# Two-layer modulated trunk with retention, short convolution and SwiGLU feed-forward

A Trainium2 kernel in Tile, and a series of changes to it. Each change is traced through the code, then its result is given.

The residual stream stays in SBUF as `x`, sixteen slices of 128 features by 256 tokens, and every block updates it in place. Weights arrive through `nc.sync` DMAs in the order in which they are used; `prepare` splits each half chunk into an F32R `hi` and `lo` pair on the scalar and vector engines, and the tensor engine accumulates their products in eight one-bank PSUM buffers of the tag `bank`. Layer 0 runs retention over eight heads and layer 1 a three-tap convolution, and each is followed by a SwiGLU block in two halves; the modulation columns after layer 0's first scale and shift are computed along the way by `paced` and `needed`. The tensor engine keeps the written order through `tc.manual_schedule`, while semaphores and slot waits come from the tracked reads and writes of each tile. At the end `x` is scaled by `final_gain`, multiplied by the reciprocal root of the mean square, and stored by the nine DMAs of `OUT_SPLIT`.

## The inputs

The reference program's inputs, by name, type and shape:

~~~text
x: float32 [1, 256, 2048]
c: float32 [1, 2048]
positions: int32 [1, 256]
w_mod: float32 [2, 2048, 12288]
b_mod: float32 [2, 12288]
norm1_g: float32 [2, 2048]
norm2_g: float32 [2, 2048]
ret_w_in: float32 [1, 2048, 12288]
ret_w_out: float32 [1, 4096, 2048]
conv_w_in: float32 [1, 2048, 6144]
conv_w: float32 [1, 3, 2048]
conv_w_out: float32 [1, 2048, 2048]
gla_w_in: float32 [0, 2048, 6160]
gla_w_gate_up: float32 [0, 16, 1024]
gla_b_gate: float32 [0, 1024]
gla_w_out: float32 [0, 2048, 2048]
pool_w: float32 [0, 4, 512, 512]
pool_scale: float32 [0, 2048]
ffn_w_in: float32 [2, 2048, 11264]
ffn_w_out: float32 [2, 5632, 2048]
final_g: float32 [2048]
~~~

## The kernel

This version passes the check below.

~~~python
import math
from contextlib import ExitStack
import numpy as np
import concourse.bass as bass
import concourse.tile as tile
from concourse import mybir
from concourse._compat import with_exitstack
F32 = mybir.dt.float32
F32R = mybir.dt.float32r
I32 = mybir.dt.int32
AF = mybir.ActivationFunctionType
ALU = mybir.AluOpType
PSUM = bass.MemoryType.PSUM
P = 128
D = 2048
S = 256
KT = D // P
DEPTH = 2
EPS = 1e-6
HEADS = 8
DK = 256
DV = 512
DFF = 5632
FT = DFF // P
CONV_W = 3
ROPE_BASE = 10000.0
CHUNK = 2048
HALF = 1024
SPANS = (((0, 1), (0, 2)), ((2, 3), (0, 6)), ((0, 1), (2, 10)), ((2, 3), (6, 12)), ((4,), (0, 16)))
HEAD_ORDER = (4, 0, 2, 1, 5, 3, 6, 7)
ROW_STEPS = (1.4, 2.0)
START_RAWS = 4
LEAD = 6
ROOTS_AT, SPREAD_AT = 1, 3
OUT_SPLIT = (
    (0, 2, "vector"), (2, 3, "gpsimd"), (3, 6, "vector"), (6, 7, "gpsimd"), (7, 9, "vector"),
    (9, 11, "gpsimd"), (11, 13, "vector"), (13, 14, "gpsimd"), (14, 16, "vector"),
)
LEAD_RET, LEAD_CONV, LEAD_FFN = 6, 4, 2
AHEAD = 2
MOD_LEAD = 64
MOST = 0.045
MOD_PRIO = -300
STEPS = (8, 8, 20)
RAW_BUFS = 3
PART_BUFS = 4
LEFT, ENDS, EARLIER = 8, 2, 120
Q0, K0, V0, G0 = 0, HEADS * DK, 2 * HEADS * DK, 2 * HEADS * DK + HEADS * DV
SH1, SC1, GT1, SH2, SC2, GT2 = range(6)
class Group:
    def __init__(self, cols, width=P, ks=range(KT)):
        self.items = [c if isinstance(c, tuple) else (c, width) for c in cols]
        self.cols, self.ks = [c for c, _ in self.items], list(ks)
        self.n = sum(w for _, w in self.items) // P
def ret_in_groups():
    qkg, v = [], []
    for h in range(HEADS):
        q = [Q0 + h * DK + i * P for i in range(2)]
        k = [K0 + h * DK + i * P for i in range(2)]
        qkg.append([q, k, [(G0 + h * DV, DV)]])
        v.append(Group([V0 + h * DV], DV))
    done = [0] * HEADS
    spans = []
    for heads, (a, b) in SPANS:
        assert all(done[h] == a for h in heads)
        for h in heads:
            done[h] = b
        spans.append(Group([c for h in heads for part in qkg[h] for c in part], ks=range(a, b)))
    rest = [[Group(c, ks=range(done[h], KT)) for c in qkg[h]] for h in range(HEADS)]
    return spans, list(zip(rest, v))
def led(cols):
    return [Group(cols[:LEAD])] + [Group([c]) for c in cols[LEAD:]]
def out_groups(parts, tail, lead):
    cols = [c * P for c in range(KT)]
    out = []
    for ks in parts:
        led = cols[:lead]
        out.append([Group(led, ks=ks[:-tail])] + [Group([c], ks=ks[-tail:]) for c in led])
        out[-1] += [Group([c], ks=ks) for c in cols[lead:]]
    return out
def halves(rows):
    n = rows // P // 2
    return [range(n), range(n, 2 * n)]
def head_rows():
    n = DV // P
    ks = [n * h + i for h in HEAD_ORDER for i in range(n)]
    return [ks[: len(ks) // 2], ks[len(ks) // 2 :]]
def conv_in_groups():
    return led([part * D + j * P for j in range(KT) for part in range(3)])
def ffn_in_groups():
    n = FT // 2
    cols = [[part * DFF + j * P for j in range(s * n, (s + 1) * n) for part in range(2)] for s in range(2)]
    return [led(cols[0]), [Group([c]) for c in cols[1]]]
RET_SPANS, RET_HEADS = ret_in_groups()
FIRST_KS = SPANS[0][1][1]
RET_OUT = out_groups(head_rows(), DV // P, LEAD_RET)
CONV_IN = conv_in_groups()
CONV_OUT = out_groups([range(KT)], 1, LEAD_CONV)[0]
FFN_IN = ffn_in_groups()
FFN_OUT = out_groups(halves(DFF), 2, LEAD_FFN)
def in_use_order():
    for g in RET_SPANS:
        yield "ret_w_in", 0, g
    for n, h in enumerate(HEAD_ORDER):
        qkg, v = RET_HEADS[h]
        for g in qkg[:2] + [v] + qkg[2:]:
            yield "ret_w_in", 0, g
        if n % (HEADS // 2) == HEADS // 2 - 1:
            for g in RET_OUT[n // (HEADS // 2)]:
                yield "ret_w_out", 0, g
    for layer in range(DEPTH):
        if layer == 1:
            for g in CONV_IN:
                yield "conv_w_in", 0, g
            for g in CONV_OUT:
                yield "conv_w_out", 0, g
        for part in range(2):
            for g in FFN_IN[part]:
                yield "ffn_w_in", layer, g
            for g in FFN_OUT[part]:
                yield "ffn_w_out", layer, g
def laid_out(arrays):
    total = sum(g.n * P * len(g.ks) for _, _, g in in_use_order())
    out = np.empty((total // CHUNK, P, CHUNK), np.float32)
    at = 0
    for key, i, g in in_use_order():
        for k in g.ks:
            for c, w in g.items:
                o = at % CHUNK
                out[at // CHUNK, :, o : o + w] = arrays[key][i, k * P : (k + 1) * P, c : c + w]
                at += w
    assert at == total and total % CHUNK == 0
    return out
def columns(v):
    return np.ascontiguousarray(v.reshape(-1, P).T)
def table():
    inv = ROPE_BASE ** -np.linspace(0.0, 1.0, DK // 2)
    gamma = 1.0 - 2.0 ** (-5.0 - np.arange(HEADS))
    lag = np.arange(S)[None, :] - np.arange(P)[:, None]
    decay = np.where(lag >= 0, gamma[:, None, None] ** np.maximum(lag, 0), 0.0) * DK**-0.5
    parts = [inv[:, None], np.eye(P), decay.transpose(1, 0, 2).reshape(P, HEADS * S)]
    return np.ascontiguousarray(np.concatenate(parts, axis=1).astype(np.float32))
@with_exitstack
def trunk(ctx: ExitStack, tc: tile.TileContext, x_in, c_in, pos_in, w_mod, cols_in, tab_in, w_all, out):
    nc = tc.nc
    const = ctx.enter_context(tc.tile_pool(name="const", bufs=1))
    work = ctx.enter_context(tc.tile_pool(name="work", bufs=2))
    wpool = ctx.enter_context(tc.tile_pool(name="wpool", bufs=PART_BUFS))
    ps = ctx.enter_context(tc.tile_pool(name="ps", bufs=8, space=PSUM))
    serial = [0]
    def name(s):
        serial[0] += 1
        return f"{s}_{serial[0]}"
    def tmp(tag, shape=(P, S), dtype=F32, pool=work, bufs=None):
        return pool.tile(list(shape), dtype, tag=tag, name=name(tag), bufs=bufs)
    ctx.enter_context(tc.manual_schedule(engines={mybir.EngineType.PE}))
    ones = const.tile([P, P], F32, tag="ones", name="ones")
    nc.vector.memset(ones, 1.0)
    cb = const.tile([P, D], F32, tag="cb", name="cb")
    x4 = [const.tile([P, 4, S], F32, tag=f"x{i}", name=f"x{i}") for i in range(0, KT, 4)]
    x = [t[:, j, :] for t in x4 for j in range(4)]
    n_cols = cols_in.shape[1]
    cols = const.tile([P, n_cols], F32, tag="cols", name="cols")
    at = [0]
    def taken(n):
        at[0] += n
        return cols[:, at[0] - n : at[0]]
    b_mod = taken(DEPTH * 6 * KT)
    gain = [[taken(KT) for _ in range(DEPTH)] for _ in range(2)]
    final_gain = taken(KT)
    conv_w = [taken(KT) for _ in range(CONV_W)]
    assert at[0] == n_cols
    tab = const.tile([P, 1 + P], F32, tag="tab", name="tab")
    inv_freq, ident = tab[:, 0:1], tab[:, 1 : 1 + P]
    half = const.tile([P, 2], F32, tag="half", name="half")
    nc.vector.memset(half, -0.5)
    mod_a = [[const.tile([P, KT], F32, tag=f"a{l}{i}", name=f"a{l}{i}") for i in range(2)] for l in range(DEPTH)]
    mod_s = [[const.tile([P, KT], F32, tag=f"s{l}{i}", name=f"s{l}{i}") for i in range(2)] for l in range(DEPTH)]
    mod_g = [[const.tile([P, KT], F32, tag=f"g{l}{i}", name=f"g{l}{i}") for i in range(2)] for l in range(DEPTH)]
    def mod_raw(t, pool=wpool, bufs=RAW_BUFS):
        raw = pool.tile([P, CHUNK], F32, tag="raw", name=name("raw"), bufs=bufs)
        nc.sync.dma_start(raw, w_mod[t])
        return raw
    def modulation(layer, which, j):
        t = layer * 6 * KT + which * KT + j
        raw = mod_raw(t)
        total = tmp("msum", (P, 1), bufs=4)
        with tc.high_priority(offset=MOD_PRIO):
            nc.vector.scalar_tensor_tensor(raw, raw, 1.0, cb, op0=ALU.mult, op1=ALU.mult, accum_out=total)
        b = b_mod[:, t : t + 1]
        norm = 0 if which < SH2 else 1
        if which in (SC1, SC2):
            m = tmp("mcol", (P, 1), bufs=4)
            nc.gpsimd.tensor_scalar(m, total, b, 1.0, op0=ALU.add, op1=ALU.add)
            dst = mod_a[layer][norm][:, j : j + 1]
            nc.gpsimd.tensor_tensor(dst, m, gain[norm][layer][:, j : j + 1], op=ALU.mult)
        else:
            dst = (mod_s if which in (SH1, SH2) else mod_g)[layer][norm][:, j : j + 1]
            nc.gpsimd.tensor_tensor(dst, total, b, op=ALU.add)
    todo = []
    for layer in range(DEPTH):
        order = [GT1, SC2, SH2, GT2] if layer == 0 else [SC1, SH1, GT1, SC2, SH2, GT2]
        todo += [(layer, which, j) for which in order for j in range(KT)]
    n_mod = len(todo)
    todo.reverse()
    first = RET_SPANS[0].n * FIRST_KS
    early = sum(g.n * len(g.ks) for g in RET_SPANS)
    plan_mod = [(early, 0), (1024, 18), (1984, 49), (5184, 9 * KT), (5888, n_mod)]
    units, allowed = [0], [0.0]
    def paced(n):
        units[0] += n
        due = 0
        for (a, i), (b, j) in zip(plan_mod, plan_mod[1:]):
            if units[0] >= a:
                due = min(j, i + (units[0] - a) * (j - i) // (b - a))
        allowed[0] = min(allowed[0] + n * MOST, 2.0) if n <= 64 else 0.0
        while todo and n_mod - len(todo) < due and allowed[0] >= 1.0:
            allowed[0] -= 1.0
            modulation(*todo.pop())
    def needed(layer, which, last=KT - 1):
        while any(m[:2] == (layer, which) and m[2] <= last for m in todo):
            modulation(*todo.pop())
    order = [(g, k, c, w) for _, _, g in in_use_order() for k in g.ks for c, w in g.items]
    order.reverse()
    n_halves = w_all.shape[0] * CHUNK // HALF
    ready, taken_cols, raws, fetched, n_fetched = [], [0], [], [], [0]
    def fetch():
        raw = wpool.tile([P, CHUNK], F32, tag="raw", name=name("raw"), bufs=RAW_BUFS)
        nc.sync.dma_start(raw, w_all[n_fetched[0]])
        n_fetched[0] += 1
        fetched.append(raw)
    def prepare(between=None):
        n = prepared[0]
        if n == n_halves:
            return
        prepared[0] += 1
        i = n * HALF % CHUNK
        if i == 0:
            if not fetched:
                fetch()
            raws[:] = [fetched.pop(0)]
            while first <= units[0] < early and len(fetched) < RAW_BUFS - 1 and n_fetched[0] < w_all.shape[0]:
                fetch()
        raw = raws[0][:, i : i + HALF]
        hi = wpool.tile([P, HALF], F32R, tag="hi", name=name("hi"))
        lo = wpool.tile([P, HALF], F32R, tag="lo", name=name("lo"))
        nc.scalar.copy(hi, raw)
        if between:
            between()
        nc.vector.tensor_tensor(lo, raw, hi.bitcast(F32), op=ALU.subtract)
        ready.append((hi, lo))
    prepared = [0]
    def take(group, k, col, width=P):
        assert order.pop() == (group, k, col, width)
        i = taken_cols[0] % HALF
        if i == 0:
            if ready and taken_cols[0]:
                ready.pop(0)
            while len(ready) < 1 + AHEAD * (units[0] >= first):
                n = len(ready)
                prepare()
                if len(ready) == n:
                    break
        taken_cols[0] += width
        return [t[:, i : i + width] for t in ready[0]]
    def bank():
        return ps.tile([P, 2, S], F32, tag="bank", name=name("bank"))
    asides, since = [], [0]
    def ticked(n):
        since[0] += n
        if asides and since[0] >= asides[0][0]:
            asides.pop(0)[1]()
            since[0] = 0
    def product(g, act, base=0, before=None, banks=None, last=True):
        fresh = not banks
        banks = banks or [bank() for _ in g.cols]
        for k in g.ks:
            if before:
                before(k)
            h = act[k - base]
            for c, pt in zip(g.cols, banks):
                hi, lo = take(g, k, c)
                nc.tensor.matmul(
                    pt, hi, h, start=fresh and k == g.ks[0], stop=False, skip_group_check=True
                )
                nc.tensor.matmul(
                    pt[:, 1, :], lo, h[:, 0, :], start=False, stop=last and k == g.ks[-1], skip_group_check=True
                )
            ticked(len(g.cols))
        paced(len(g.cols) * len(g.ks))
        return banks
    def by_token(banks, hi, lo, h, first, last):
        for t, pt in enumerate(banks):
            o = pt.rearrange("p a b -> p (a b)")
            ht = h[:, :, t * P : (t + 1) * P]
            nc.tensor.matmul(o, ht[:, 0, :], hi, start=first, stop=False)
            nc.tensor.matmul(o, ht[:, 0, :], lo, start=False, stop=False)
            nc.tensor.matmul(o, ht[:, 1, :], hi, start=False, stop=last)
    def packed(g, act, base=0, before=None, between=None, banks=None):
        banks = banks or [bank() for _ in range((g.n + 1) // 2)]
        for k in g.ks:
            if before:
                before(k)
            h = act[k - base]
            at = 0
            for i, (c, width) in enumerate(g.items):
                if between and i == len(g.items) // 2:
                    between(k)
                hi, lo = take(g, k, c, width)
                if width == DV:
                    by_token(banks[at // 2 : at // 2 + 2], hi, lo, h, k == g.ks[0], k == g.ks[-1])
                    at += 4
                    continue
                pt = banks[at // 2][:, at % 2, :]
                first, last = k == g.ks[0] and at % 2 == 0, k == g.ks[-1]
                nc.tensor.matmul(pt, hi, h[:, 0, :], start=first, stop=False, skip_group_check=True)
                nc.tensor.matmul(pt, hi, h[:, 1, :], start=False, stop=False, skip_group_check=True)
                nc.tensor.matmul(pt, lo, h[:, 0, :], start=False, stop=last, skip_group_check=True)
                at += 1
            ticked(g.n)
        paced(g.n * len(g.ks))
        return banks
    def summed(pt, dst=None, at=slice(0, S)):
        low = tmp("low", bufs=3)
        nc.scalar.copy(low[:, at], pt[:, 1, at])
        dst = tmp("sum", bufs=4) if dst is None else dst
        nc.vector.tensor_tensor(dst, pt[:, 0, at], low[:, at], op=ALU.add)
        return dst
    def split(dst, src, at=slice(0, S)):
        nc.scalar.copy(dst[:, 0, at], src)
        nc.vector.tensor_tensor(dst[:, 1, at], src, dst[:, 0, at].bitcast(F32), op=ALU.subtract)
    def squares(acc, t, tag="acc"):
        if acc is None:
            acc = tmp(tag, bufs=1)
            nc.scalar.activation(acc, t, AF.Square)
        else:
            sq = tmp("sq", bufs=2)
            nc.scalar.activation(sq, t, AF.Square)
            nc.vector.tensor_tensor(acc, acc, sq, op=ALU.add)
        return acc
    def norm_sums(accs):
        pt = bank()
        for t in range(2):
            for i, acc in enumerate(accs):
                nc.tensor.matmul(
                    pt[:, 0, t : t + 1], acc[:, t * P : (t + 1) * P], ones[:, 0:1],
                    start=i == 0, stop=i == len(accs) - 1,
                )
        return pt
    def norm_roots(pt, n):
        return roots_of(pt[:, 0, 0:2], n)
    def roots_of(total, n):
        r = tmp("rs", (P, 2), bufs=4)
        nc.vector.tensor_scalar(r, total, 1.0 / n, EPS, op0=ALU.mult, op1=ALU.add)
        r2 = tmp("rs", (P, 2), bufs=4)
        nc.gpsimd.tensor_tensor(r2, r, half, op=ALU.pow)
        return r2
    def norm_spread(r):
        pb = bank()
        for t in range(2):
            nc.tensor.matmul(
                pb[:, 0, t * P : (t + 1) * P], r[:, t : t + 1].to_broadcast([P, P]), ident, start=True, stop=True
            )
        return pb[:, 0, :]
    def rstd(accs, n):
        return norm_spread(norm_roots(norm_sums(accs), n))
    def scaled(j, rb, layer, norm):
        u = tmp("u", bufs=3)
        nc.vector.scalar_tensor_tensor(
            u, x[j], mod_a[layer][norm][:, j : j + 1], rb, op0=ALU.mult, op1=ALU.mult
        )
        return u
    def shifted(h, u, j, layer, norm):
        shift = mod_s[layer][norm][:, j : j + 1]
        nc.scalar.activation(h[:, 0, :], u, AF.Identity, bias=shift)
        nc.vector.scalar_tensor_tensor(
            h[:, 1, :], u, shift, h[:, 0, :].bitcast(F32), op0=ALU.add, op1=ALU.subtract
        )
    def modulated(h, j, rb, layer, norm):
        shifted(h, scaled(j, rb, layer, norm), j, layer, norm)
    hpool = ctx.enter_context(tc.tile_pool(name="hpool", bufs=1))
    hpool.tile([P, LEFT], F32, tag="aside", name="aside")
    h_all = hpool.tile([P, (KT + 1) * (ENDS + 2 * S)], F32R, tag="h", name="h")
    hpool.tile([P, 88], F32, tag="beside", name="beside")
    def rows_at(o):
        return [
            h_all[:, o + 2 * S * j : o + 2 * S * (j + 1)].rearrange("p (a b) -> p a b", a=2) for j in range(KT)
        ]
    h = rows_at(EARLIER)
    raw_all = h_all.rearrange("p (k n) -> p k n", k=KT + 1)[:, :KT, :]
    def scaled_only(layer, norm, j):
        needed(layer, SC2 if norm else SC1, j)
        a = mod_a[layer][norm][:, j : j + 1]
        high, low = raw_all[:, j, ENDS : ENDS + S], raw_all[:, j, ENDS + S :]
        nc.scalar.activation(high, x[j], AF.Identity, scale=a)
        nc.vector.scalar_tensor_tensor(low, x[j], a, high.bitcast(F32), op0=ALU.mult, op1=ALU.subtract)
    def normed(accs, layer, norm, g):
        needed(layer, SH2 if norm else SH1)
        shift = mod_s[layer][norm].unsqueeze(2)
        ends = [raw_all[:, :, i : i + 1] for i in range(ENDS)]
        nc.scalar.copy(ends[0], shift)
        nc.vector.tensor_tensor(ends[1], shift, ends[0].bitcast(F32), op=ALU.subtract)
        banks = [bank().rearrange("p a b -> p (a b)")[:, : S + 2] for _ in g.cols]
        made = [0]
        def more(n):
            while made[0] < n:
                modulated(h[made[0]], made[0], root, layer, norm)
                made[0] += 1
        for k in g.ks:
            high, low = raw_all[:, k, : ENDS + S], raw_all[:, k, ENDS + S :]
            for c, pt in zip(g.cols, banks):
                hi, lo = take(g, k, c)
                nc.tensor.matmul(pt, hi, high, start=k == 0, stop=False, skip_group_check=True)
                nc.tensor.matmul(pt[:, 2:], hi, low, start=False, stop=False, skip_group_check=True)
                nc.tensor.matmul(pt, lo, high, start=False, stop=k == KT - 1, skip_group_check=True)
            if k == ROOTS_AT:
                r = norm_roots(norm_sums(accs), D)
            elif k == SPREAD_AT:
                root = tmp("rb", bufs=1)
                nc.scalar.copy(root, norm_spread(r))
            elif k > SPREAD_AT:
                more(min(k, made[0] + 2))
        more(KT)
        paced(len(g.cols) * len(g.ks))
        def total(pt, dst=None):
            low_end = tmp("end", (P, 1), bufs=4)
            nc.scalar.copy(low_end, pt[:, 1:2])
            end = tmp("end", (P, 1), bufs=4)
            nc.scalar.activation(end, pt[:, 0:1], AF.Identity, bias=low_end)
            t = tmp("low", bufs=3)
            nc.vector.tensor_tensor(t, pt[:, 2:], root, op=ALU.mult)
            dst = tmp("sum", bufs=4) if dst is None else dst
            nc.scalar.activation(dst, t, AF.Identity, bias=end)
            return dst
        return [lambda dst=None, pt=pt: total(pt, dst) for pt in banks]
    def output(groups, act, which, last, after=None, base=None):
        layer, gate = which[0], mod_g[which[0]][which[1] == GT2]
        first, *groups = groups
        base, acc = first.ks[0] if base is None else base, None
        banks = product(first, act, base, last=False)
        for j, g in enumerate(groups):
            needed(*which, j)
            col = gate[:, j : j + 1]
            if last and j == KT - 1:
                (pt,) = packed(g, act, base)
                nc.vector.scalar_tensor_tensor(x[j], pt[:, 0, :], col, x[j], op0=ALU.mult, op1=ALU.add)
                acc = [acc, squares(None, x[j], "acc1")]
                if after:
                    after(j)
                return acc
            (pt,) = product(g, act, base, banks=banks[j : j + 1])
            t = tmp("sum", bufs=4)
            nc.vector.scalar_tensor_tensor(t, pt[:, 1, :], col, x[j], op0=ALU.mult, op1=ALU.add)
            nc.vector.scalar_tensor_tensor(x[j], pt[:, 0, :], col, t, op0=ALU.mult, op1=ALU.add)
            if last:
                acc = squares(acc, x[j])
            if after:
                after(j)
    with ExitStack() as inner:
        rm = inner.enter_context(tc.tile_pool(name="rmid", bufs=1))
        def angles():
            both = rm.tile([P, 2, S], I32, tag="mid17", name=name("angles"))
            pos, ang = both[:, 0, :], both[:, 1, :].bitcast(F32)
            nc.sync.dma_start(pos, pos_in.to_broadcast([P, S]))
            magic = 1.5 * 2.0**23
            two_pi = 2.0 * math.pi
            parts = []
            rest = two_pi
            for bits in (8, 8, 8):
                e = math.floor(math.log2(rest))
                q = 2.0 ** (e + 1 - bits)
                parts.append(math.floor(rest / q) * q)
                rest -= parts[-1]
            parts.append(rest)
            k = pos.bitcast(F32)
            def angle():
                nc.vector.tensor_copy(ang, pos)
                nc.vector.tensor_scalar(ang, ang, inv_freq, None, op0=ALU.mult)
            def turns(turn):
                nc.vector.tensor_scalar(k, ang, 1.0 / two_pi, turn, op0=ALU.mult, op1=ALU.add)
                nc.vector.tensor_scalar(k, k, magic, None, op0=ALU.add)
                nc.vector.tensor_scalar(k, k, -magic, None, op0=ALU.add)
            def rest_of(dst, shift):
                r = ang
                for part in parts:
                    nc.vector.scalar_tensor_tensor(dst, k, -part, r, op0=ALU.mult, op1=ALU.add)
                    r = dst
                if shift:
                    nc.vector.tensor_scalar(r, r, shift, None, op0=ALU.add)
                nc.vector.tensor_scalar(r, r, 3.1415925, -3.1415925, op0=ALU.min, op1=ALU.max)
            def functions():
                for dst in (sin, cos):
                    nc.scalar.activation(dst, dst, AF.Sin)
            return [
                angle, lambda: turns(0.0), lambda: rest_of(sin, 0.0),
                lambda: turns(0.25), lambda: rest_of(cos, math.pi / 2), functions,
            ]
        sin = rm.tile([P, S], F32, tag="sin", name="sin")
        cos = rm.tile([P, S], F32, tag="cos", name="cos")
        ahead = {}
        free, tag_of = [f"mid{n}" for n in range(20)], {}
        def rm_tile(key, dtype=F32):
            tag_of[key] = free.pop(0)
            return rm.tile([P, 2, S], dtype, tag=tag_of[key], name=name("rm"))
        def held(key, pt):
            if key in ahead:
                nc.vector.tensor_tensor(ahead[key], ahead[key], pt, op=ALU.add)
            else:
                ahead[key] = rm_tile(key)
                nc.scalar.copy(ahead[key], pt)
        with tc.tile_pool(name="start", bufs=1) as sp:
            raws_of, totals = {}, {}
            def loaded(which, k):
                if k < KT:
                    raws_of[which, k] = mod_raw(which * KT + k, sp, START_RAWS)
            def reduced(which, k):
                if k < KT:
                    raw = raws_of.pop((which, k))
                    total = totals[which, k] = tmp("msum", (P, 1), bufs=4)
                    nc.vector.scalar_tensor_tensor(raw, raw, 1.0, cb, op0=ALU.mult, op1=ALU.mult, accum_out=total)
            def column(which, k):
                dst = (mod_a if which == SC1 else mod_s)[0][0][:, k : k + 1]
                if which == SC1:
                    scale, bias = gain[0][0][:, k : k + 1], gain_1[:, k : k + 1]
                else:
                    scale, bias = 1.0, b_mod[:, which * KT + k : which * KT + k + 1]
                nc.scalar.activation(dst, totals.pop((which, k)), AF.Identity, bias=bias, scale=scale)
                return dst
            normed_x = {}
            def norm_two(i):
                t = normed_x[i] = rm.tile([P, 2, S], F32, tag=f"mid{18 + i % 2}", name=name("two"))
                both = x4[i // 2][:, 2 * (i % 2) : 2 * (i % 2) + 2, :]
                nc.vector.tensor_tensor(t, both, rb.unsqueeze(1).to_broadcast([P, 2, S]), op=ALU.mult)
            def row(k):
                a, b = (column(SC1, k), column(SH1, k)) if k else first_cols
                t = normed_x[k // 2][:, k % 2, :]
                full = tmp("u", bufs=3)
                if k:
                    nc.scalar.activation(full, t, AF.Identity, bias=b, scale=a)
                else:
                    nc.vector.tensor_scalar(full, t, a, b, op0=ALU.mult, op1=ALU.add)
                nc.scalar.activation(h[k][:, 0, :], t, AF.Identity, bias=b, scale=a)
                return lambda: nc.vector.tensor_tensor(
                    h[k][:, 1, :], full, h[k][:, 0, :].bitcast(F32), op=ALU.subtract
                )
            def both_reduced(k):
                reduced(SC1, k + 1)
                after_scale(k)
                ahead_of(k + 2)
            def after_scale(k):
                reduced(SH1, k + 1)
                if k % 2 == 0 and k + 2 < KT:
                    norm_two(k // 2 + 1)
            def ahead_of(k):
                loaded(SC1, k)
                loaded(SH1, k)
                if k < FIRST_KS + 2:
                    fetch()
            with tc.manual_schedule(engines={mybir.EngineType.DVE, mybir.EngineType.Activation}):
                c_row = sp.tile([1, D], F32, tag="raw", name=name("raw"), bufs=START_RAWS)
                nc.sync.dma_start(c_row, c_in)
                for i in range(4):
                    nc.sync.dma_start(x4[i], x_in[:, 4 * i : 4 * i + 4, :])
                loaded(SC1, 0)
                nc.sync.dma_start(cols, cols_in)
                loaded(SH1, 0)
                nc.sync.dma_start(tab, tab_in[:, : 1 + P])
                fetch()
                nc.scalar.activation(half, half, AF.Silu)
                nc.vector.memset(half, -0.5)
                eps = const.tile([P, 1], F32, tag="eps", name="eps")
                nc.vector.memset(eps, EPS)
                ahead_of(1)
                spread_c = []
                for i in range(0, D, 2 * S):
                    pt = bank().rearrange("p a b -> p (a b)")
                    nc.tensor.matmul(pt, ones[0:1, :], c_row[:, i : i + 2 * S], start=True, stop=True)
                    spread_c.append(pt)
                def silu(i):
                    nc.scalar.activation(cb[:, 2 * S * i : 2 * S * i + 2 * S], spread_c[i], AF.Silu)
                def square(i):
                    sq = [rm.tile([P, 2, S], F32, tag=f"mid{2 * i + n}", name=name("sq")) for n in range(2)]
                    for n in range(2):
                        nc.scalar.activation(sq[n], x4[i][:, 2 * n : 2 * n + 2, :], AF.Square)
                    return sq
                def added(a, b):
                    for n in range(2):
                        nc.vector.tensor_tensor(a[n], a[n], b[n], op=ALU.add)
                acc = square(0)
                for i in range(1, 4):
                    added(acc, square(i))
                for i in range(4):
                    silu(i)
                nc.vector.tensor_tensor(acc[0], acc[0], acc[1], op=ALU.add)
                nc.vector.tensor_tensor(acc[0][:, 0, :], acc[0][:, 0, :], acc[0][:, 1, :], op=ALU.add)
                pt = norm_sums([acc[0][:, 0, :]])
                reduced(SC1, 0)
                gain_1 = const.tile([P, KT], F32, tag="gain1", name="gain1")
                nc.vector.scalar_tensor_tensor(
                    gain_1, b_mod[:, SC1 * KT : (SC1 + 1) * KT], 1.0, gain[0][0], op0=ALU.add, op1=ALU.mult
                )
                reduced(SH1, 0)
                mean = tmp("rs", (P, 2), bufs=4)
                nc.scalar.activation(mean, pt[:, 0, 0:2], AF.Identity, bias=eps, scale=1.0 / D)
                first_cols = [column(SC1, 0)]
                r = tmp("rs", (P, 2), bufs=4)
                nc.gpsimd.tensor_tensor(r, mean, half, op=ALU.pow)
                rb = tmp("rb", bufs=1)
                nc.scalar.copy(rb, norm_spread(r))
                norm_two(0)
                first_cols.append(column(SH1, 0))
                banks = [bank() for _ in range(8)]
                def before(k):
                    low = []
                    prepare(lambda: low.append(row(k)))
                    low[0]()
                pts = packed(RET_SPANS[0], h, before=before, between=both_reduced, banks=banks)
                prepare()
                prepare()
                for i, pt in enumerate(pts):
                    held(divmod(i, 4), pt)
            due, step = [], [0.0]
            at = 0.0
            for k in range(FIRST_KS, KT):
                steps = ROW_STEPS[k >= SPANS[1][1][1]]
                due.append((at, lambda k=k: (row(k)(), ahead_of(k + 2))))
                due.append((at + steps / 3, lambda k=k: reduced(SC1, k + 1)))
                due.append((at + steps * 2 / 3, lambda k=k: after_scale(k)))
                at += steps
            for i, turn in enumerate(angles()):
                due.append((at + (i + 1) * 0.5, turn))
            def more(n):
                while due and step[0] >= due[0][0]:
                    due.pop(0)[1]()
                step[0] += n / (2.0 * HEADS)
            def span(g):
                n = g.n // 2
                return packed(
                    g, h, before=lambda k: more(n), between=lambda k: more(n), banks=[bank() for _ in range(n)]
                )
            with tc.manual_schedule(engines={mybir.EngineType.DVE, mybir.EngineType.Activation}):
                for (heads, _), g in zip(SPANS[1:-1], RET_SPANS[1:-1]):
                    for i, pt in enumerate(span(g)):
                        key = (heads[i // 4], i % 4)
                        if key not in ahead or i < 4:
                            held(key, pt)
                        else:
                            due.append((step[0] + 0.2 * (i - 4), lambda key=key, pt=pt: held(key, pt)))
                    due.sort(key=lambda d: d[0])
                for i, pt in enumerate(span(RET_SPANS[-1])):
                    ahead[4, i] = pt
                while due:
                    due.pop(0)[1]()
        mid = [None] * (4 * HEADS)
        rp = inner.enter_context(tc.tile_pool(name="rpool", bufs=1))
        def rope(s, tag, ours):
            a = tmp("qa", (P, 2, S), pool=rp, bufs=1)
            nc.vector.tensor_tensor(a, s, cos.unsqueeze(1).to_broadcast([P, 2, S]), op=ALU.mult)
            b = s if ours else tmp("qs", (P, 2, S), pool=rp, bufs=1)
            nc.vector.tensor_tensor(b, s, sin.unsqueeze(1).to_broadcast([P, 2, S]), op=ALU.mult)
            nc.vector.tensor_tensor(a[:, 0, :], a[:, 0, :], b[:, 1, :], op=ALU.subtract)
            nc.vector.tensor_tensor(a[:, 1, :], a[:, 1, :], b[:, 0, :], op=ALU.add)
            dst = rp.tile([P, 2, 2, S], F32R, tag=tag, name=name(tag))
            nc.scalar.copy(dst[:, 0, :, :], a)
            nc.vector.tensor_tensor(dst[:, 1, :, :], a, dst[:, 0, :, :].bitcast(F32), op=ALU.subtract)
            return dst
        def gate(s):
            g = rp.tile([P, 2, S], F32, tag="sg", name=name("sg"), bufs=2)
            nc.scalar.activation(g, s, AF.Silu)
            return g.rearrange("p a b -> p (a b)")
        def values(head, g):
            pts = packed(g, h)
            v = rp.tile([P, 2, 2, DV], F32R, tag="v", name=name("v"))
            for t, pt in enumerate(pts):
                o = pt.rearrange("p a b -> p (a b)")
                nc.scalar.copy(v[:, t, 0, :], o)
                nc.vector.tensor_tensor(v[:, t, 1, :], o, v[:, t, 0, :].bitcast(F32), op=ALU.subtract)
            return v
        def scores(head, q, k):
            decay = rp.tile([P, S], F32, tag="decay", name=name("decay"), bufs=1)
            nc.sync.dma_start(decay, tab_in[:, 1 + P + head * S : 1 + P + (head + 1) * S])
            both = []
            for jt in range(2):
                at = slice(jt * P, S)
                n = S - jt * P
                pt = bank()
                for d in range(2):
                    kd = k[:, :, d, jt * P : (jt + 1) * P]
                    nc.tensor.matmul(
                        pt[:, :, at], kd[:, 0, :], q[:, :, d, at], start=d == 0, stop=False, skip_group_check=True
                    )
                    nc.tensor.matmul(
                        pt[:, 1, at], kd[:, 1, :], q[:, 0, d, at], start=False, stop=d == 1, skip_group_check=True
                    )
                s = tmp("sum", bufs=4)[:, :n]
                summed(pt, s, at)
                nc.vector.tensor_tensor(s, s, decay[:, :n], op=ALU.mult)
                sp = rp.tile([P, 2, n], F32R, tag=f"sp{jt}", name=name("sp"))
                split(sp, s, slice(0, n))
                both.append(sp)
            return both
        def mixed(head, both, v, sg):
            total = tmp("osum", (P, 2), bufs=2)
            pts, os = [], []
            def outputs(t):
                pt = bank().rearrange("p a b -> p (a b)")
                pts.append(pt)
                n = 0
                for jt in range(t + 1):
                    sp = both[jt][:, :, (t - jt) * P : (t - jt + 1) * P]
                    for i, j in ((0, 0), (0, 1), (1, 0)):
                        nc.tensor.matmul(pt, sp[:, i, :], v[:, jt, j, :], start=n == 0, stop=n == 3 * t + 2)
                        n += 1
                sq = rp.tile([P, DV], F32, tag="o", name=name("sq"), bufs=2)
                nc.scalar.activation(sq, pt, AF.Square, accum_out=total[:, t : t + 1])
            def normed_outputs():
                r = roots_of(total, DV)
                for t, pt in enumerate(pts):
                    o = rp.tile([P, DV], F32, tag="o", name=name("o"), bufs=2)
                    nc.vector.scalar_tensor_tensor(o, pt, r[:, t : t + 1], sg[t], op0=ALU.mult, op1=ALU.mult)
                    os.append(o)
            def last_outputs():
                outputs(1)
                normed_outputs()
            def ends():
                turned = [bank() for _ in range(2)]
                for t, o in enumerate(os):
                    for i in range(4):
                        nc.tensor.transpose(
                            turned[i // 2][:, i % 2, t * P : (t + 1) * P], o[:, i * P : (i + 1) * P], ident
                        )
                for i in range(4):
                    n = 4 * head + i
                    mid[n] = rm_tile(("mid", n), F32R)
                    split(mid[n], turned[i // 2][:, i % 2, :])
            return list(zip(STEPS, [lambda: outputs(0), last_outputs, ends]))
        def pair(head, i):
            g = RET_HEADS[head][0][i]
            if not g.ks:
                return [ahead[head, n] for n in ((i,) if i < 2 else (2, 3))]
            sums = packed(g, h)
            for j, pt in enumerate(sums):
                key = (head, i + j)
                if key in tag_of:
                    free.append(tag_of.pop(key))
                if key in ahead:
                    s = tmp("qs", (P, 2, S), pool=rp, bufs=1)
                    nc.vector.tensor_tensor(s, ahead[key], pt, op=ALU.add)
                    sums[j] = s
            return sums
        def projections(head):
            q = rope(*pair(head, 0), "q", (head, 0) in ahead)
            k = rope(*pair(head, 1), "k", (head, 1) in ahead)
            v = values(head, RET_HEADS[head][1])
            sp = scores(head, q, k)
            sg = [gate(s) for s in pair(head, 2)]
            asides.extend(mixed(head, sp, v, sg))
            since[0] = 0
        def ret_out(part, last):
            after = (lambda j: scaled_only(0, 1, j)) if last else None
            acc = output(RET_OUT[part], mid, (0, GT1), last, after, base=0)
            assert not asides
            for n in range(len(mid)):
                if ("mid", n) in tag_of:
                    free.append(tag_of.pop(("mid", n)))
            return acc
        for n, head in enumerate(HEAD_ORDER):
            projections(head)
            if n == HEADS // 2 - 1:
                ret_out(0, False)
        acc = ret_out(1, True)
        h = rows_at(0)
    mpool = ctx.enter_context(tc.tile_pool(name="mpool", bufs=1))
    def sums(g):
        (pt,) = product(g, h)
        return lambda dst=None: summed(pt, dst)
    def swiglu(layer, acc, after):
        n = FT // 2
        for part, groups in enumerate(FFN_IN):
            mid = [mpool.tile([P, 2, S], F32R, tag=f"mid{i}", name=name("mid")) for i in range(n)]
            pending, done = [], 0
            for i, g in enumerate(groups):
                pending += [sums(g)] if part or i else normed(acc, layer, 1, g)
                while len(pending) >= 2:
                    a, b = pending[:2]
                    pending = pending[2:]
                    s = a()
                    g1 = tmp("silu", pool=mpool, bufs=2)
                    nc.scalar.activation(g1, s, AF.Silu)
                    s = b()
                    m = tmp("m", pool=mpool, bufs=2)
                    nc.vector.tensor_tensor(m, s, g1, op=ALU.mult)
                    split(mid[done], m)
                    done += 1
            acc = output(FFN_OUT[part], mid, (layer, GT2), part == 1, after if part else None)
        return acc
    acc = swiglu(0, acc, lambda j: scaled_only(1, 0, j))
    mid = [mpool.tile([P, 2, S], F32R, tag=f"mid{i}", name=name("mid")) for i in range(KT)]
    pending, done = [], 0
    for i, g in enumerate(CONV_IN):
        pending += [sums(g)] if i else normed(acc, 1, 0, g)
        while len(pending) >= 3:
            pb, pc, pu = pending[:3]
            pending = pending[3:]
            j = done
            b, c, u = pb(tmp("bsum", pool=mpool, bufs=2)), pc(), pu()
            cu = tmp("cu", (P, CONV_W - 1 + S), pool=mpool, bufs=2)
            nc.vector.memset(cu[:, : CONV_W - 1], 0.0)
            nc.vector.tensor_tensor(cu[:, CONV_W - 1 :], c, u, op=ALU.mult)
            y = tmp("y", pool=mpool, bufs=2)
            nc.vector.tensor_scalar(y, cu[:, 0:S], conv_w[0][:, j : j + 1], None, op0=ALU.mult)
            for i in range(1, CONV_W):
                nc.vector.scalar_tensor_tensor(
                    y, cu[:, i : i + S], conv_w[i][:, j : j + 1], y, op0=ALU.mult, op1=ALU.add
                )
            nc.vector.tensor_tensor(y, y, b, op=ALU.mult)
            split(mid[j], y)
            done += 1
    acc = output(CONV_OUT, mid, (1, GT1), True, lambda j: scaled_only(1, 1, j))
    parts = []
    def with_gain(j):
        part = next(p for p in OUT_SPLIT if p[0] <= j < p[1])
        if j == part[0]:
            parts.append(tmp(f"out{j}", (P, part[1] - j, S), pool=mpool, bufs=1))
        nc.scalar.activation(
            parts[-1][:, j - part[0], :], x[j], AF.Identity, scale=final_gain[:, j : j + 1]
        )
    acc = swiglu(1, acc, with_gain)
    assert not todo
    rb = rstd(acc, D)
    rbs = tmp("rbs", pool=mpool, bufs=1)
    nc.scalar.copy(rbs, rb)
    for (i, j, engine), o in zip(OUT_SPLIT, parts):
        for n in range(j - i):
            if engine == "vector":
                nc.vector.tensor_tensor(o[:, n, :], o[:, n, :], rb, op=ALU.mult)
            else:
                nc.gpsimd.tensor_tensor(o[:, n, :], o[:, n, :], rbs, op=ALU.mult)
        nc.sync.dma_start(out[:, i:j, :], o)
def kernel(**inputs):
    import concourse.bacc as bacc
    from concourse.bass_utils import run_bass_kernel_spmd
    a = {k: np.asarray(v) for k, v in inputs.items()}
    arrays = {
        "x_in": np.ascontiguousarray(a["x"][0].T.reshape(KT, P, S).transpose(1, 0, 2)),
        "c_in": np.ascontiguousarray(a["c"]),
        "pos_in": np.ascontiguousarray(a["positions"]),
        "w_mod": np.ascontiguousarray(a["w_mod"].transpose(0, 2, 1)).reshape(DEPTH * 6 * KT, P, D),
        "cols_in": np.ascontiguousarray(
            np.concatenate(
                [columns(a[k]) for k in ("b_mod", "norm1_g", "norm2_g", "final_g", "conv_w")], axis=1
            )
        ),
        "tab_in": table(),
    }
    arrays["w_all"] = laid_out(a)
    nc = bacc.Bacc("TRN2", target_bir_lowering=False, num_devices=1)
    aps = {
        k: nc.dram_tensor(k, v.shape, mybir.dt.from_np(v.dtype), kind="ExternalInput").ap() for k, v in arrays.items()
    }
    out = nc.dram_tensor("out", (P, KT, S), F32, kind="ExternalOutput").ap()
    with tile.TileContext(nc) as tc:
        trunk(
            tc,
            *[aps[k] for k in ("x_in", "c_in", "pos_in", "w_mod", "cols_in", "tab_in", "w_all")],
            out,
        )
    r = run_bass_kernel_spmd(nc, [arrays], core_ids=[0])
    got = r.results[0]["out"]
    return np.ascontiguousarray(got.transpose(1, 0, 2).reshape(D, S).T)[None]
~~~

## The check

Each version is built for the chip and then run in the instruction-level simulator with its race detector on. The run must end, and the outputs must be finite and agree with the reference within bounds. A version can fail by a data race (a PSUM bank conflict among them), a semaphore race, a deadlock, NaN or inf, wrong values, a read of memory that it has not written, or a refusal by the build. The simulator fills memory that was never written with NaN and refuses most reads of bytes that still belong to an earlier tile. Tile gives a tile its slot at its first write; tiles of one tag take their slots in the order in which the code first writes them, while other ready work may be reordered; a deadlock over slots is found when the kernel is built.

## Change 1, to the kernel above

~~~diff
--- before.py
+++ after.py
@@ -32,10 +32,7 @@
 START_RAWS = 4
 LEAD = 6
 ROOTS_AT, SPREAD_AT = 1, 3
-OUT_SPLIT = (
-    (0, 2, "vector"), (2, 3, "gpsimd"), (3, 6, "vector"), (6, 7, "gpsimd"), (7, 9, "vector"),
-    (9, 11, "gpsimd"), (11, 13, "vector"), (13, 14, "gpsimd"), (14, 16, "vector"),
-)
+OUT_SPLIT = ((0, 0, 2), (0, 2, 4), (1, 0, 2), (1, 2, 3), (1, 3, 4))
 LEAD_RET, LEAD_CONV, LEAD_FFN = 6, 4, 2
 AHEAD = 2
 MOD_LEAD = 64
@@ -338,13 +335,16 @@
             nc.scalar.activation(sq, t, AF.Square)
             nc.vector.tensor_tensor(acc, acc, sq, op=ALU.add)
         return acc
-    def norm_sums(accs):
+    def norm_sums(accs, factor=None, between=None):
         pt = bank()
-        for t in range(2):
-            for i, acc in enumerate(accs):
+        factor = ones[:, 0:1] if factor is None else factor
+        for i, acc in enumerate(accs):
+            if i and between:
+                between()
+            for t in range(2):
                 nc.tensor.matmul(
                     pt[:, 0, t : t + 1], acc[:, t * P : (t + 1) * P], ones[:, 0:1],
-                    start=i == 0, stop=i == len(accs) - 1,
+                    start=i == 0 and t == 0, stop=i == len(accs) - 1, skip_group_check=True,
                 )
         return pt
     def norm_roots(pt, n):
@@ -817,26 +817,39 @@
             split(mid[j], y)
             done += 1
     acc = output(CONV_OUT, mid, (1, GT1), True, lambda j: scaled_only(1, 1, j))
-    parts = []
+    gained = mpool.tile([P, KT, S], F32, tag="gained", name="gained")
     def with_gain(j):
-        part = next(p for p in OUT_SPLIT if p[0] <= j < p[1])
-        if j == part[0]:
-            parts.append(tmp(f"out{j}", (P, part[1] - j, S), pool=mpool, bufs=1))
-        nc.scalar.activation(
-            parts[-1][:, j - part[0], :], x[j], AF.Identity, scale=final_gain[:, j : j + 1]
-        )
+        nc.scalar.activation(gained[:, j, :], x[j], AF.Identity, scale=final_gain[:, j : j + 1])
     acc = swiglu(1, acc, with_gain)
     assert not todo
-    rb = rstd(acc, D)
-    rbs = tmp("rbs", pool=mpool, bufs=1)
-    nc.scalar.copy(rbs, rb)
-    for (i, j, engine), o in zip(OUT_SPLIT, parts):
-        for n in range(j - i):
-            if engine == "vector":
-                nc.vector.tensor_tensor(o[:, n, :], o[:, n, :], rb, op=ALU.mult)
+    mean = tmp("mean", (P, 1), pool=mpool, bufs=1)
+    nc.vector.memset(mean, 1.0 / D)
+    whole = {}
+    def turned(t, c, js):
+        if (t, c) not in whole:
+            whole[t, c] = bank().rearrange("p a b -> p (a b)")
+        for j in js:
+            nc.tensor.transpose(
+                whole[t, c][:, (j - 4 * c) * P : (j - 4 * c + 1) * P], gained[:, j, t * P : (t + 1) * P], ident
+            )
+    order_of = [(t, c) for t in range(2) for c in range(KT // 4)]
+    def first_turns():
+        for t, c in order_of[:2]:
+            turned(t, c, range(4 * c, 4 * c + 4))
+    total = norm_sums(acc, mean, first_turns)
+    root = tmp("rs", (P, 2), bufs=4)
+    nc.vector.tensor_scalar(root, total[:, 0, 0:2], EPS, -0.5, op0=ALU.add, op1=ALU.pow)
+    for t, c in order_of[2:]:
+        turned(t, c, range(4 * c, 4 * c + 4))
+    y = [mpool.tile([P, D], F32, tag=f"y{t}", name=f"y{t}") for t in range(2)]
+    for t, i, j in OUT_SPLIT:
+        for c in range(i, j):
+            dst, factor = y[t][:, 4 * P * c : 4 * P * (c + 1)], root[:, t : t + 1]
+            if c % 2:
+                nc.vector.tensor_scalar(dst, whole[t, c], factor, None, op0=ALU.mult)
             else:
-                nc.gpsimd.tensor_tensor(o[:, n, :], o[:, n, :], rbs, op=ALU.mult)
-        nc.sync.dma_start(out[:, i:j, :], o)
+                nc.scalar.activation(dst, whole[t, c], AF.Identity, scale=factor)
+        nc.sync.dma_start(out[t, :, 4 * P * i : 4 * P * j], y[t][:, 4 * P * i : 4 * P * j])
 def kernel(**inputs):
     import concourse.bacc as bacc
     from concourse.bass_utils import run_bass_kernel_spmd
@@ -858,7 +871,7 @@
     aps = {
         k: nc.dram_tensor(k, v.shape, mybir.dt.from_np(v.dtype), kind="ExternalInput").ap() for k, v in arrays.items()
     }
-    out = nc.dram_tensor("out", (P, KT, S), F32, kind="ExternalOutput").ap()
+    out = nc.dram_tensor("out", (2, P, D), F32, kind="ExternalOutput").ap()
     with tile.TileContext(nc) as tc:
         trunk(
             tc,
@@ -867,4 +880,4 @@
         )
     r = run_bass_kernel_spmd(nc, [arrays], core_ids=[0])
     got = r.results[0]["out"]
-    return np.ascontiguousarray(got.transpose(1, 0, 2).reshape(D, S).T)[None]
+    return np.ascontiguousarray(got.reshape(S, D))[None]
~~~

The final normalisation now transposes gained activations on the tensor engine, scales them per token into `y`, and stores `out` token-major, with new `factor` and `between` arguments on `norm_sums`. Two things are to be checked: whether `total[:, 0, 0:2]` holds the mean of squares over `D` when `EPS` is added, and whether `gained`, `y0` and `y1` fit in SBUF beside every other live pool.

`norm_sums` binds `factor`, but its matmul still multiplies by `ones[:, 0:1]`. The tile `mean`, filled with 1/2048 and passed as `factor`, is never read. So `total[:, 0, 0:2]` holds plain sums of squares, and adding `EPS` and raising to -0.5 would leave `y` too small by a factor of about 45. That fault shows only in values, which need a finished build.

Per partition, `mpool` holds 22 `mid` tags of 2 KiB (44), two buffers of 1 KiB each for `silu`, `m`, `bsum` and `y` (8), and `cu` at just over 2: about 54 KiB. The change adds `gained` with 16 × 256 × 4 bytes (16 KiB), `y0` and `y1` (8 KiB each) and the small `mean`, which makes about 86 KiB.

Still open are `wpool` with 24 + 16 + 16 = 56 KiB, `hpool` with about 34.5, `const` with about 27 and `work` with about 15.5, together 133. The Trainium skill ("SBUF — State Buffer") gives about 208 KiB usable, so some 75 remain. `mpool` cannot be placed, and the build stops there.

Verdict: the build refuses it.

Result: the version was refused by the build.

~~~text
ValueError: Not enough space for pool "mpool" with 86.09375 kb per partition, max_allocated=0 in MemoryType.SB. There was 74.59375 kb per partition left
  Pool allocated at kernel.py:773
  line 876, in kernel: trunk(
~~~

## Change 2, to the kernel above

~~~diff
--- before.py
+++ after.py
@@ -32,10 +32,7 @@
 START_RAWS = 4
 LEAD = 6
 ROOTS_AT, SPREAD_AT = 1, 3
-OUT_SPLIT = (
-    (0, 2, "vector"), (2, 3, "gpsimd"), (3, 6, "vector"), (6, 7, "gpsimd"), (7, 9, "vector"),
-    (9, 11, "gpsimd"), (11, 13, "vector"), (13, 14, "gpsimd"), (14, 16, "vector"),
-)
+OUT_SPLIT = ((0, 0, 2), (0, 2, 4), (1, 0, 2), (1, 2, 3), (1, 3, 4))
 LEAD_RET, LEAD_CONV, LEAD_FFN = 6, 4, 2
 AHEAD = 2
 MOD_LEAD = 64
@@ -338,13 +335,15 @@
             nc.scalar.activation(sq, t, AF.Square)
             nc.vector.tensor_tensor(acc, acc, sq, op=ALU.add)
         return acc
-    def norm_sums(accs):
+    def norm_sums(accs, between=None):
         pt = bank()
-        for t in range(2):
-            for i, acc in enumerate(accs):
+        for i, acc in enumerate(accs):
+            if i and between:
+                between()
+            for t in range(2):
                 nc.tensor.matmul(
                     pt[:, 0, t : t + 1], acc[:, t * P : (t + 1) * P], ones[:, 0:1],
-                    start=i == 0, stop=i == len(accs) - 1,
+                    start=i == 0 and t == 0, stop=i == len(accs) - 1, skip_group_check=True,
                 )
         return pt
     def norm_roots(pt, n):
@@ -817,26 +816,34 @@
             split(mid[j], y)
             done += 1
     acc = output(CONV_OUT, mid, (1, GT1), True, lambda j: scaled_only(1, 1, j))
-    parts = []
     def with_gain(j):
-        part = next(p for p in OUT_SPLIT if p[0] <= j < p[1])
-        if j == part[0]:
-            parts.append(tmp(f"out{j}", (P, part[1] - j, S), pool=mpool, bufs=1))
-        nc.scalar.activation(
-            parts[-1][:, j - part[0], :], x[j], AF.Identity, scale=final_gain[:, j : j + 1]
-        )
+        nc.scalar.activation(x[j], x[j], AF.Identity, scale=final_gain[:, j : j + 1])
     acc = swiglu(1, acc, with_gain)
     assert not todo
-    rb = rstd(acc, D)
-    rbs = tmp("rbs", pool=mpool, bufs=1)
-    nc.scalar.copy(rbs, rb)
-    for (i, j, engine), o in zip(OUT_SPLIT, parts):
-        for n in range(j - i):
-            if engine == "vector":
-                nc.vector.tensor_tensor(o[:, n, :], o[:, n, :], rb, op=ALU.mult)
+    whole = {}
+    def turned(t, c, js):
+        if (t, c) not in whole:
+            whole[t, c] = bank().rearrange("p a b -> p (a b)")
+        for j in js:
+            nc.tensor.transpose(
+                whole[t, c][:, (j - 4 * c) * P : (j - 4 * c + 1) * P], x[j][:, t * P : (t + 1) * P], ident
+            )
+    order_of = [(t, c) for t in range(2) for c in range(KT // 4)]
+    def first_turns():
+        for t, c in order_of[:2]:
+            turned(t, c, range(4 * c, 4 * c + 4))
+    root = norm_roots(norm_sums(acc, first_turns), D)
+    for t, c in order_of[2:]:
+        turned(t, c, range(4 * c, 4 * c + 4))
+    y = [mpool.tile([P, D], F32, tag=f"y{t}", name=f"y{t}") for t in range(2)]
+    for t, i, j in OUT_SPLIT:
+        for c in range(i, j):
+            dst, factor = y[t][:, 4 * P * c : 4 * P * (c + 1)], root[:, t : t + 1]
+            if c % 2:
+                nc.vector.tensor_scalar(dst, whole[t, c], factor, None, op0=ALU.mult)
             else:
-                nc.gpsimd.tensor_tensor(o[:, n, :], o[:, n, :], rbs, op=ALU.mult)
-        nc.sync.dma_start(out[:, i:j, :], o)
+                nc.scalar.activation(dst, whole[t, c], AF.Identity, scale=factor)
+        nc.sync.dma_start(out[t, :, 4 * P * i : 4 * P * j], y[t][:, 4 * P * i : 4 * P * j])
 def kernel(**inputs):
     import concourse.bacc as bacc
     from concourse.bass_utils import run_bass_kernel_spmd
@@ -858,7 +865,7 @@
     aps = {
         k: nc.dram_tensor(k, v.shape, mybir.dt.from_np(v.dtype), kind="ExternalInput").ap() for k, v in arrays.items()
     }
-    out = nc.dram_tensor("out", (P, KT, S), F32, kind="ExternalOutput").ap()
+    out = nc.dram_tensor("out", (2, P, D), F32, kind="ExternalOutput").ap()
     with tile.TileContext(nc) as tc:
         trunk(
             tc,
@@ -867,4 +874,4 @@
         )
     r = run_bass_kernel_spmd(nc, [arrays], core_ids=[0])
     got = r.results[0]["out"]
-    return np.ascontiguousarray(got.transpose(1, 0, 2).reshape(D, S).T)[None]
+    return np.ascontiguousarray(got.reshape(S, D))[None]
~~~

The final gain is now applied in place to `x[j]`, and the tail transposes `x` on the tensor engine, scales it per token into `y` and stores `out` token-major. Two things are to be checked: whether `squares` reads each `x[j]` before `with_gain` overwrites it, and whether both columns of `pt` in `norm_sums` accumulate correctly with the single `start` at `i == 0 and t == 0`.

In `output`, `scalar_tensor_tensor` finishes `x[j]`, then `squares` reads it, then `after(j)` runs; the last `j` has the same sequence with `"acc1"`. The Square's read is recorded before the in-place Identity's write, which must wait for it. `swiglu` passes `after` only in its second part, whose products read `h` and `mid`, so nothing later needs the unscaled `x[j]`.

Given the two tiles of `acc`, `norm_sums` issues four matmuls into one fresh bank tile. The Trainium skill ("PSUM — Partial Sum Buffer") states that the starting matmul clears the written-bits of the whole 2 KiB bank in the quadrants it writes, here all four. The `t == 1` matmul then finds its column clear and overwrites; both `i == 1` matmuls add. `first_turns` writes other banks.

`turned` puts token 128t + p on partition p and feature 128j + q in its column, so `out[t, p, f]` is token-major, and `OUT_SPLIT` covers each (t, c) once. Nine bank tiles share eight slots, but the first is freed by `roots_of`, whose matmuls precede the ninth tile's transposes on the tensor engine. `mpool` needs about 70 KiB of some 75.

Verdict: it passes the check.

Result: the version passed the check.

## Change 3, on top of change 2

~~~diff
--- before.py
+++ after.py
@@ -816,10 +816,13 @@
             split(mid[j], y)
             done += 1
     acc = output(CONV_OUT, mid, (1, GT1), True, lambda j: scaled_only(1, 1, j))
+    gained = mpool.tile([P, KT, S], F32, tag="gained", name="gained")
     def with_gain(j):
-        nc.scalar.activation(x[j], x[j], AF.Identity, scale=final_gain[:, j : j + 1])
+        nc.scalar.activation(gained[:, j, :], x[j], AF.Identity, scale=final_gain[:, j : j + 1])
     acc = swiglu(1, acc, with_gain)
     assert not todo
+    mean = tmp("mean", (P, 1), pool=mpool, bufs=1)
+    nc.vector.memset(mean, 1.0 / D)
     whole = {}
     def turned(t, c, js):
         if (t, c) not in whole:
~~~

The final gain now goes into a new `gained` tile, leaving `x[j]` unscaled, and a `mean` tile is allocated and set to `1.0 / D`. Two things are to be checked: whether the values `turned` transposes into `whole` carry the factor `final_gain`, and whether `gained` fits in SBUF beside `y0`, `y1`, the other `mpool` tiles and the pools still open.

`with_gain` now writes `gained[:, j, :]` and leaves `x[j]` as the plain residual, while `turned` still transposes `x[j][:, t * P : (t + 1) * P]`. No line reads `gained`, so `whole` and then `y` would lack the factor `final_gain`. `mean` is set and never read either. The missing gain is a fault of values and could appear only once the kernel is built.

Per partition, `mpool` already holds 22 `mid` tags of 2 KiB (44), `silu`, `m`, `bsum` and `y` with two 1 KiB buffers each (8), `cu` at just over 2, and `y0` and `y1` at 8 each: about 70 KiB. `gained` adds 16 × 256 × 4 bytes, which is 16 KiB, and `mean` a few bytes, for about 86 KiB.

Open at the same time are `wpool` (56 KiB), `hpool` (about 34.5), `const` (about 27) and `work` (about 15.5), together about 133. Of some 208 KiB usable per partition about 75 remain. The 70 KiB fitted and 86 do not, so the build stops at the allocation of `mpool`.

Verdict: the build refuses it.

Result: the version was refused by the build.

~~~text
ValueError: Not enough space for pool "mpool" with 86.09375 kb per partition, max_allocated=0 in MemoryType.SB. There was 74.59375 kb per partition left
  Pool allocated at kernel.py:772
  line 873, in kernel: trunk(
~~~

## Change 4, to the kernel above

~~~diff
--- before.py
+++ after.py
@@ -338,13 +338,16 @@
             nc.scalar.activation(sq, t, AF.Square)
             nc.vector.tensor_tensor(acc, acc, sq, op=ALU.add)
         return acc
-    def norm_sums(accs):
+    def norm_sums(accs, factor=None, between=None):
         pt = bank()
-        for t in range(2):
-            for i, acc in enumerate(accs):
+        factor = ones[:, 0:1] if factor is None else factor
+        for i, acc in enumerate(accs):
+            if i and between:
+                between()
+            for t in range(2):
                 nc.tensor.matmul(
-                    pt[:, 0, t : t + 1], acc[:, t * P : (t + 1) * P], ones[:, 0:1],
-                    start=i == 0, stop=i == len(accs) - 1,
+                    pt[:, 0, t : t + 1], acc[:, t * P : (t + 1) * P], factor,
+                    start=i == 0 and t == 0, stop=i == len(accs) - 1, skip_group_check=True,
                 )
         return pt
     def norm_roots(pt, n):
~~~

The loops in `norm_sums` are exchanged, only its first matmul carries `start`, the group check is skipped, and optional `factor` and `between` arguments are added. Two things are to be checked: whether the `t == 1` column of `pt` begins from a fresh value without its own `start`, and whether `factor` resolves to the `ones` column for every existing caller of `norm_sums`.

`norm_sums` takes its own `bank()` tile, `[P, 2, S]` in fp32, which is exactly one 2 KiB bank. The matmul at `i == 0 and t == 0` writes column 0 on 128 partitions. The Trainium skill ("PSUM — Partial Sum Buffer") states that such a starting matmul clears the written-bits of the whole bank in every quadrant it touches.

The next matmul, `t == 1` without `start`, finds column 1 clear, so it overwrites whatever an earlier use of the bank left and sets the bit. At `i == 1` both bits are set and both columns add. With the loops exchanged, a second `start` at `t == 1` would have cleared column 0's bit before its second term; none is issued. `norm_roots` and the start phase read only `pt[:, 0, 0:2]`, the two columns written.

The three callers are `norm_sums(accs)` in `normed`, `norm_sums(accs)` in `rstd` and `norm_sums([acc[0][:, 0, :]])` in the start phase. Each passes one argument, so `factor` becomes `ones[:, 0:1]` and `between` stays None. The sums are those of the kernel above, in another issue order.

Verdict: it passes the check.

Result: the version passed the check.
